# A change to a kernel

A Trainium2 kernel in raw Bass. Each change is traced through the code before it is run; then its result is given, and at the end why.

## The inputs

From the reference program:

~~~python
D_MODEL = 2048
BATCH = 1
SEQ = 256
DEPTH = 1
GRID_W = 64
CTX_LEN = 256
GLA_HEADS = 4
GLA_DK = 128
GLA_DV = 256
GLA_KEY_WIDTH = GLA_HEADS * GLA_DK
GLA_VAL_WIDTH = GLA_HEADS * GLA_DV
GATE_RANK = 16
GATE_TAU = 16.0
CHUNK = 64
FOURIER_GROUPS = 4
FOURIER_GROUP_DIM = 256
FOURIER_WIDTH = FOURIER_GROUPS * FOURIER_GROUP_DIM
N_BRANCHES = 2
D_FF = 4 * D_MODEL
N_MOD = 6
EPS = 1e-6
POS_TEMP = 10000.0
IN_SPLIT_WIDTHS = (GLA_KEY_WIDTH, GLA_KEY_WIDTH, GLA_VAL_WIDTH, GLA_VAL_WIDTH,
                   GATE_RANK, GATE_RANK, FOURIER_WIDTH, N_BRANCHES * D_MODEL)
IN_WIDTH = (2 * GLA_KEY_WIDTH + 2 * GLA_VAL_WIDTH + 2 * GATE_RANK
            + FOURIER_WIDTH + N_BRANCHES * D_MODEL)
HEAD_DIM = 128
D_MIX = D_MODEL
W_A = 6 * HEAD_DIM
W_B = 6 * HEAD_DIM
N_POOL_GROUPS = 4
POOL_WINDOWS = (2, 4, 8, 16)
G_C = HEAD_DIM
W_C = N_POOL_GROUPS * G_C
D_IN_TOT = 3 * W_A + 2 * W_B + W_C
K_SHORT = 3
K_CONFORMER = 31
K_FFN = 3
D_FF_2 = 5632
RMS_EPS = 1e-6
def setup_inputs(seed=0):
    out = dict(first_inputs(seed))
    for name, value in second_inputs(seed + 1).items():
        if name != "x":
            out[name + "_2"] = value
    return out
def setup_inputs(seed=0):
    import zlib
    import numpy as np
    out = dict(_drawn_inputs(seed))
    spreads = {}
    factors = {'ctx': 3.048,
     'c_ctx': 4.659,
     'norm1_g': 2.803,
     'b_lr_f': 7.175,
     'b_lr_b': 8.0,
     'gla_norm_g': 7.379,
     'conv_b_bias_2': 5.937,
     'ln_b_bias_2': 8.0,
     'conv_ffn_bias_2': 6.973,
     'norm2_g': 4.602}
    for name, (base, spread) in spreads.items():
        noise = np.random.default_rng([zlib.crc32(name.encode()), seed]).standard_normal(out[name].shape)
        drawn = base * np.exp(spread * noise) if base else spread * noise
        out[name] = __import__('jax').numpy.asarray(drawn.astype(out[name].dtype))
    for name, factor in factors.items():
        out[name] = (out[name] * factor).astype(out[name].dtype)
    return out
~~~

## The kernel

This version passes the check below. Parts that the changes do not touch are left out, as marked.

~~~python
import concourse.bass as bass
from concourse import mybir
from contextlib import ExitStack
P = 128
D = 2048
NT = 256
KT = D // P
GC = 512
NSLOT = 4
MODS = 6
HEADS, DK, DV = 4, 128, 256
KEYW, VALW, RANK = HEADS * DK, HEADS * DV, 16
# ... lines 13 to 29 left out
FT = FF2 // P
PROWS = [("c", KT), ("c_ctx", KT), ("b_mod", MODS * KT), ("norm1_g", KT), ("norm2_g", KT),
         ("final_norm_g", KT), ("norm_mix_pre_2", KT), ("norm_mix_post_2", KT), ("norm_ffn_pre_2", KT),
         ("norm_ffn_post_2", KT), ("gla_norm_g", DV // P), ("conv_a_w_2", 3 * TA),
# ... lines 34 to 37 left out
    COL[_name] = _n
    _n += _rows
NPARAM = _n
# ... lines 41 to 47 stand in the diff
    def inside(self, i, uses, frees):
        return Turns([a + i * uses for a in self.u], [a + i * b for a, b in zip(self.f, frees)])
    def passed(self, n, uses, frees):
        self.u = [a + n * uses for a in self.u]
        self.f = [a + n * b for a, b in zip(self.f, frees)]
def build(nc, ins, out):
# ... lines 54 to 57 left out
    with ctx:
# ... lines 59 to 72 left out
        hh = sb("hh", [P, KT, NT], f32r)
        hl = sb("hl", [P, KT, NT], f32r)
        tmp = sb("tmp", [P, 2, 4 * NT])
# ... lines 76 to 85 left out
        mpre = sb("mpre", [P, 2, 2, KT])
        mods = sb("mods", [P, 4 * KT])
        a2 = sb("a2", [P, KT])
        fixed = sb("fixed", [P, 4, 16])
        oss = sb("oss", [P, 2, 2 * HEADS])
        (stage_x, posT, ch, cl, lab, keb, tq, state, dft, mh, ml) = overlay(
            "region_a", 32768,
            [("stage_x", [P, 2, D], f32), ("posT", [P, KT, NT], f32)],
            [("ch", [P, KT, NT], f32r), ("cl", [P, KT, NT], f32r)],
            [("lab", [P, 2, KEYW], f32), ("keb", [P, 2, KEYW], f32), ("tq", [P, 2, KEYW], f32),
             ("state", [P, 2, HEADS, DV], f32), ("dft", [P, 2, 2 * NT], f32)],
            [("mh", [P, KT, NT], f32r), ("ml", [P, KT, NT], f32r)])
        (xT, kiT, qdT, sT, wlr, lrn, lrT, dec, con2, yfh, yfl, xT2) = overlay(
            "region_x", 16384,
            [("xT", [P, KT, NT], f32)],
# ... lines 101 to 104 left out
            [("xT2", [P, KT, NT], f32)])
        (stage_c, ctxT, csig, qn, kn, vn, un, ckn, cvn, oh, ol, sg, osb, pbuf, uT, cacc, yT, up1, up2, outn) = overlay(
            "region_b", 36864,
            [("stage_c", [P, 2, D], f32), ("ctxT", [P, KT, NT], f32),
             ("csig", [P, 2, KT], f32)],
# ... lines 110 to 114 left out
            [("yT", [P, KT, NT], f32), ("up1", [P, 4, NT], f32), ("up2", [P, 4, NT], f32)],
            [("outn", [P, 2, D], f32)])
        spill = nc.dram_tensor("spill", [P, KT * NT], f32, kind="Internal").ap()
# ... lines 118 to 125 left out
        tiles = lambda ap: ap.rearrange("p (t n) -> p t n", n=NT)
        pcol = lambda name, i=0, n=1: par[:, COL[name] + i:COL[name] + i + n]
        raw_full = [sem(f"raw_full{s}") for s in range(NSLOT)]
        hi_done = [sem(f"hi_done{s}") for s in range(NSLOT)]
        lo_done = [sem(f"lo_done{s}") for s in range(NSLOT)]
# ... lines 131 to 137 stand in the diff
            sg_a mt_ok mhi_ok mlo_ok x_back sg_v relu_ok rsq_ok hhi_ok hid_ok
            bsig_ok tap_ok a_ok mxh_ok mxl_ok pooled_ok pool_ps pool_sb pw_in ln_d ln_sq ln_ps ln_rt
            ln_z ln_sg vt_ok ct_ok cd_ok gs_ok gm_ok fhi_ok fid_ok gate_ok mrg_ok tap2_ok gu_ok out_ps out_sb stored""".split()
        S = {n: sem(n) for n in names}
# ... lines 142 to 152 left out
        def conv_hi(act, st, slots, width=GC, after3=False):
            for s, j, _ in pieces(slots):
                hi_piece(act, st, s, j, width, after3)
        def hi_piece(act, st, s, j, width=GC, after3=False):
# ... lines 157 to 160 left out
            if not (isinstance(st.u[o], int) and st.u[o] == 0):
                act.wait_ge(used[o], 2 * st.u[o] - 1 + j)
            if after3 and s == 1:
                act.wait_ge(used[s], 2 * st.u[s] - 1 + j)
            nc.scalar.activation(whi[:, r, :, 0:width], raw[:, s, 2 * j:2 * j + 2, 0:width],
                                 ACT.Copy).then_inc(hi_done[s], 1)
            if j == 1:
                st.u[s] = st.u[s] + 1
        def conv_lo(dve, st, slots, width=GC, behind=None):
            for s, j, _ in pieces(slots):
# ... lines 171 to 186 left out
        def group_done(eng, st, slots=4):
            eng.wait_ge(used[slots - 1], 2 * st.u[slots - 1])
        def mm_feature(pe, st, i, hi, lo, frees, slots=4, first=0, ntile=4, into=None, ready=None,
                       which=None, free=None):
            which = range(slots) if which is None else which
            if free:
                pe.wait_ge(*free)
            else:
                pe.wait_ge(acc_free[i], st.f[i])
            for n, s in enumerate(which):
                if ready:
                    ready(n)
                for j in range(2):
                    r = (2 * s + j) % 4
                    pe.wait_ge(lo_done[s], 2 * st.u[s] + j + 1)
                    for k in range(2):
                        kt = first + 4 * n + 2 * j + k
                        for t in range(ntile):
                            dst = acc[i][:, t * NT:(t + 1) * NT]
                            cols = slice(t * P, (t + 1) * P)
                            begin = kt == first and t % 2 == 0
                            nc.tensor.matmul(dst, whi[:, r, k, cols], hi[:, kt, :], start=begin, stop=False,
                                             skip_group_check=True)
                            nc.tensor.matmul(dst, whi[:, r, k, cols], lo[:, kt, :], start=False, stop=False,
                                             skip_group_check=True)
                            last = nc.tensor.matmul(dst, wlo[:, r, k, cols], hi[:, kt, :], start=False,
                                                    stop=kt == first + 4 * len(which) - 1,
                                                    skip_group_check=True)
                    last.then_inc(used[s], 1)
                st.u[s] = st.u[s] + 1
            st.f[i] = st.f[i] + frees
        def mod_piece(pe, st, i, s, j):
# ... lines 219 to 222 left out
            for k in range(2):
                kt = 4 * s + 2 * j + k
# ... lines 225 to 227 left out
            last.then_inc(used[s], 1)
# ... lines 229 to 232 left out
        def mod_turn(pe, n, i):
            pe.wait_ge(S["mrow_ok"], n + 1)
# ... lines 235 to 238 left out
        def mod_row(dve, st, i):
            group_done(dve, st)
            nc.vector.tensor_copy(mrow[:, :], acc[i][0:4, 0:GC]).then_inc(S["mrow_ok"], 1)
# ... lines 242 to 265 left out
        def mod_ticks_act(act, st, ticks, count):
            for _ in range(count):
                _, _, s, j = ticks.step()
# ... lines 269 to 277 left out
        def mm_token(pe, st, i, width, with_ctx, ready=None):
# ... lines 279 to 283 left out
            for s in range(4):
                if ready:
                    ready(s)
                for j in range(2):
                    r = (2 * s + j) % 4
                    pe.wait_ge(lo_done[s], 2 * st.u[s] + j + 1)
                    for k in range(2):
                        kt = 4 * s + 2 * j + k
# ... lines 292 to 299 left out
                    last.then_inc(used[s], 1)
# ... lines 301 to 319 left out
        def norm_squares(act, k, src):
            for q in range(4):
                n = 4 * k + q
                if n >= 2:
                    act.wait_ge(S["ms_ok"], n - 1)
                nc.scalar.activation(tiles(tmp[:, q % 2, :]), src[:, 4 * q:4 * q + 4, :], ACT.Square)\
                    .then_inc(S["sq_ok"], 1)
        def norm_sums(pe, k, bank):
            for q in range(4):
                pe.wait_ge(S["sq_ok"], 4 * k + q + 1)
                for t in range(4):
                    last = nc.tensor.matmul(bank[:, 0:NT], ones[:, :], tmp[:, q % 2, t * NT:(t + 1) * NT],
                                            start=q + t == 0, stop=q + t == 6)
                last.then_inc(S["ms_ok"], 1)
        def norm_root(act, k, bank, n=D, e=0):
            act.wait_ge(S["ms_ok"], 4 * k + 4)
            if k:
                act.wait_ge(S["rs_ok"], k)
            nc.scalar.activation(root[:, :], bank[:, 0:NT], ACT.Sqrt, bias=eps[:, e:e + 1],
                                 scale=1.0 / n).then_inc(S["rt_ok"], 1)
        def norm_rstd(dve, k):
            dve.wait_ge(S["rt_ok"], k + 1)
# ... lines 342 to 383 stand in the diff
            rows = tmp[:, 0, 0:NPB * P].rearrange("p (b n) -> p b n", b=NPB)
            for name, n in PROWS:
# ... lines 386 to 397 left out
            for c0, width, _ in TOKEN:
# ... lines 399 to 444 left out
        @block.gpsimd
        def _(pool):
            pool.wait_ge(S["xt_sb"], 4)
            pool.dma_start(spill, xT[:, :, :].rearrange("p t n -> p (t n)")).then_inc(S["spill_ok"], 16)
            pool.wait_ge(S["spill_ok"], 16)
            pool.wait_ge(S["lo_ok"], 4)
            for d, (w, b) in enumerate((("w_lr_f", "b_lr_f"), ("w_lr_b", "b_lr_b"))):
                pool.dma_start(wlr[0:RANK, d, :], ins[w]).then_inc(S["gla_in"], 16)
                pool.dma_start(wlr[RANK:RANK + 1, d, :], ins[b]).then_inc(S["gla_in"], 16)
# ... lines 454 to 460 stand in the diff
        @block.scalar
        def _(act):
# ... lines 463 to 472 left out
            nc.scalar.activation(csig[:, :, :], pcol("c", 0, 2 * KT).rearrange("p (v k) -> p v k", v=2),
                                 ACT.Sigmoid).then_inc(S["csig_ok"], 1)
            act.wait_ge(S["csil_ok"], 1)
            nc.scalar.activation(cv[:, :, 0:2], csil[:, :, :].rearrange("p v k -> p k v"), ACT.Copy)\
# ... lines 477 to 479 left out
            for q in range(4):
                act.wait_ge(S["xt_ps"], 5 + q)
                nc.scalar.activation(ctxT[:, 4 * q:4 * q + 4, :], tiles(mp[q % 2][:, :]), ACT.Copy)\
                    .then_inc(S["ct_sb"], 1)
            act.wait_ge(S["xt_sb"], 4)
            act.wait_ge(S["eps_ok"], 3)
            norm_squares(act, 0, xT)
            act.wait_ge(S["ct_sb"], 4)
            norm_squares(act, 1, ctxT)
            norm_root(act, 0, mp[0])
            norm_root(act, 1, mp[1])
            C = lambda *a, **k: conv_hi(act, *a, **k)
            with act.Fori(0, 3) as g:
                it = st.inside(g, 2, (0, 0))
                for b in range(2):
# ... lines 495 to 502 stand in the diff
                    group_done(act, st)
                    src = mp[n % 2][:, :].rearrange("p (t n) -> p t n", t=2)
                    if c0 == C_LR:
                        act.wait_ge(S["spill_ok"], 16)
# ... lines 507 to 509 left out
                        for t in range(2):
                            last = nc.scalar.activation(dst[:, t], src[:, t], ACT.Copy)
                    else:
                        dst = ckn[:, :, :] if c0 == C_K else cvn[:, :, c0 - C_V:c0 - C_V + GC]
                        last = nc.scalar.activation(dst, src, ACT.Copy)
# ... lines 515 to 519 left out
            for m, (src, d, t) in enumerate(SCANS):
# ... lines 521 to 527 left out
                nc.scalar.activation(tq[:, 0, :], tq[:, 0, :], ACT.Exp, scale=-1.0).then_inc(S["a_self"], 1)
# ... lines 529 to 543 left out
                if src:
                    act.wait_ge(S["qkT_ps"], l + 1)
                    nc.scalar.activation(kiT[:, :], mp[0][:, GC:2 * GC], ACT.Copy).then_inc(S["qkT_sb"], 1)
# ... lines 547 to 560 left out
            nc.scalar.activation(oss[:, 1, :], oss[:, 0, :], ACT.Sqrt, bias=eps[:, 0:1], scale=1.0 / DV)\
                .then_inc(S["ort_ok"], 1)
            for g in range(FGROUPS):
# ... lines 564 to 567 left out
                nc.scalar.activation(pbuf[:, :, 0:NT], pv[:, :, 0:NT], ACT.Copy)
                nc.scalar.activation(pbuf[:, :, NT:2 * NT], pv[:, :, NT:2 * NT], ACT.Copy, scale=-1.0)\
# ... lines 570 to 572 left out
                nc.scalar.activation(yfh[:, 2 * g:2 * g + 2, :], tiles(mp[1][:, 0:2 * NT]), ACT.Copy)\
                    .then_inc(S["yhi_ok"], 1)
                tick(T_FFT)
            for g in range(2):
                split_ahead(C, st)
                group_done(act, st)
                nc.scalar.activation(sg[:, 4 * g:4 * g + 4, :], tiles(acc[(7 + g) % 2][:, :]), ACT.Sigmoid)\
                    .then_inc(S["sg_a"], 1)
            for q in range(2):
                act.wait_ge(S["ot_ok"], q + 1)
                nc.scalar.activation(oh[:, 4 * q:4 * q + 4, :], tiles(tmp[:, q, :]), ACT.Copy)\
                    .then_inc(S["ohi_ok"], 1)
            act.wait_ge(S["olo_ok"], 2)
            with act.Fori(0, 4) as j:
                it = st.inside(j, 3, (0, 0))
                act.wait_ge(S["mlo_ok"], j + 1)
                for i in range(2):
                    split_ahead(C, it)
                    group_done(act, it)
# ... lines 592 to 598 stand in the diff
            with act.Fori(0, 4) as g:
                split_ahead(C, st.inside(g, 1, (0, 0)))
            st.passed(4, 1, (0, 0))
            all_read(act, F_OUT)
# ... lines 603 to 609 stand in the diff
                for g in range(4):
                    n = 4 * c + g
                    split_ahead(C, it)
                    group_done(act, it)
                    nc.scalar.activation(tmp[:, 0, :], acc[g % 2][:, :], ACT.Relu).then_inc(S["relu_ok"], 1)
                    act.wait_ge(S["rsq_ok"], n + 1)
                    nc.scalar.activation(mh[:, 4 * g:4 * g + 4, :], tiles(tmp[:, 1, :]), ACT.Copy)\
                        .then_inc(S["hhi_ok"], 1)
                for g in range(4):
                    split_ahead(C, it)
            st.passed(MLP_CHUNKS, 8, (0, 0))
            all_read(act, F_MLP)
            norm_squares(act, 3, xT2)
            norm_root(act, 3, mp[0])
# ... lines 624 to 630 stand in the diff
                    split_ahead(C, it)
            st.passed(2, 2, (0, 0))
            all_read(act, F_UB)
            nc.scalar.activation(uT[:, 24:30, :], uT[:, 24:30, :], ACT.Sigmoid).then_inc(S["bsig_ok"], 1)
            with act.Fori(0, 2) as g:
                it = st.inside(g, 2, (0, 0))
                for b in range(2):
                    split_ahead(C, it)
            st.passed(2, 2, (0, 0))
            split_ahead(C, st, width=C2_B - 4 * GC)
            tf = tmp[:, :, :].rearrange("p a n -> p (a n)")
            act.wait_ge(S["a_ok"], 1)
            nc.scalar.activation(mh[:, 0:TA, :], uT[:, 12:12 + TA, :], ACT.Copy).then_inc(S["mxh_ok"], 1)
            act.wait_ge(S["pool_ps"], 1)
            for t in range(TC):
                last = nc.scalar.activation(uT[:, 30 + t, :], mp[0][:, t * NT:(t + 1) * NT], ACT.Copy,
                                            scale=pcol("pool_scale_2", t))
            last.then_inc(S["pool_sb"], 1)
            act.wait_ge(S["pool_sb"], 1)
            nc.scalar.activation(mh[:, TA + TB:KT, :], uT[:, 30:34, :], ACT.Copy).then_inc(S["mxh_ok"], 1)
# ... lines 651 to 654 left out
            nc.scalar.activation(root[:, :], mp[1][:, GC:GC + NT], ACT.Sqrt, bias=eps[:, 1:2], scale=1.0 / WB)\
                .then_inc(S["ln_rt"], 1)
            act.wait_ge(S["ln_d"], 2)
            for t in range(TB):
                last = nc.scalar.activation(uT[:, 24 + t, :], uT[:, 24 + t, :], ACT.Identity,
                                            bias=pcol("ln_b_bias_2", t), scale=pcol("ln_b_gain_2", t))
# ... lines 661 to 665 left out
            nc.scalar.activation(mh[:, TA:TA + TB, :], uT[:, 24:30, :], ACT.Copy).then_inc(S["mxh_ok"], 1)
            with act.Fori(0, 4) as g:
                split_ahead(C, st.inside(g, 1, (0, 0)))
            st.passed(4, 1, (0, 0))
            all_read(act, F_OUT2)
            norm_squares(act, 5, yT)
            norm_root(act, 5, mp[0])
# ... lines 673 to 679 stand in the diff
                    split_ahead(C, it, **(kw if v else {}))
                    group_done(act, it)
                    up = (up1, up2)[v]
                    for t in range(4):
                        col = 16 * c + 4 * p + t + FT * v
                        last = nc.scalar.activation(
                            up[:, t, :], acc[v][:, t * NT:(t + 1) * NT], ACT.Identity,
                            bias=par[:, ds(COL["conv_ffn_bias_2"] + col, 1)],
                            scale=par[:, ds(COL["conv_ffn_w_2"] + 4 * FT + col, 1)])
                    last.then_inc(S["ct_ok"], 1)
                    act.wait_ge(S["cd_ok"], 2 * n + v + 1)
                    if v == 0:
                        nc.scalar.activation(tiles(tmp[:, 0, :]), up1[:, :, :], ACT.Sigmoid)\
                            .then_inc(S["gs_ok"], 1)
                    else:
                        act.wait_ge(S["gm_ok"], n + 1)
                        nc.scalar.activation(mh[:, 4 * p:4 * p + 4, :], tiles(tmp[:, 1, :]), ACT.Copy)\
                            .then_inc(S["fhi_ok"], 1)
            with act.Fori(0, 2) as c:
# ... lines 699 to 701 left out
                for g in range(4):
                    split_ahead(C, it)
# ... lines 704 to 706 left out
            for g in range(4):
                split_ahead(C, st, slots=3, last=g == 3, after3=True)
# ... lines 709 to 712 left out
        def _(dve):
            st = Turns()
            seen = [0]
            def own(ins):
# ... lines 717 to 724 stand in the diff
            conv_lo(dve, st, (0, 1))
            dve.wait_ge(S["par_ps"], 1)
# ... lines 727 to 729 left out
            nc.vector.tensor_tensor(csil[:, :, :], pcol("c", 0, 2 * KT).rearrange("p (v k) -> p v k", v=2),
# ... lines 731 to 735 left out
            C = lambda *a, **k: conv_lo(dve, *a, **k)
            def mod_evac(it, n, i):
                C(it, (2, 3))
                if not isinstance(n, int) or n:
                    mod_out(dve, n - 1, 1 - i)
                C(it, (0, 1))
# ... lines 742 to 745 left out
            for q in range(4):
                dve.wait_ge(S["xt_ps"], q + 1)
                nc.vector.tensor_tensor(xT[:, 4 * q:4 * q + 4, :], tiles(mp[q % 2][:, :]),
# ... lines 749 to 757 left out
            all_read(dve, (4, 4))
            for v in range(2):
# ... lines 760 to 767 stand in the diff
                split_ahead(C, st, width=width, nwidth=NEXT_W[n])
                group_done(dve, st)
# ... lines 770 to 785 left out
            dve.wait_ge(S["spill_ok"], 16)
# ... lines 787 to 789 left out
            for m, (src, d, t) in enumerate(SCANS):
# ... lines 791 to 843 left out
            for t in range(2):
                for h in range(HEADS):
                    n = t * HEADS + h
                    part = osb[:, t, h * DV:(h + 1) * DV]
                    last = nc.vector.tensor_scalar(part, part, oss[:, 0, n:n + 1], None, ALU.mult)
            last.then_inc(S["ons_ok"], 1)
            for g in range(FGROUPS):
                tick(T_FFT)
                dve.wait_ge(S["yhi_ok"], g + 1)
                nc.vector.tensor_tensor(yfl[:, 2 * g:2 * g + 2, :], tiles(mp[1][:, 0:2 * NT]),
# ... lines 854 to 858 left out
            for g in range(2):
                split_ahead(C, st)
                group_done(dve, st)
                i = (7 + g) % 2
                dve.wait_ge(S["sg_a"], g + 1)
                nc.vector.tensor_tensor(sg[:, 4 * g:4 * g + 4, :], tiles(acc[i][:, :]),
                                        sg[:, 4 * g:4 * g + 4, :], ALU.mult).then_inc(S["sg_v"], 1)
            dve.wait_ge(S["sg_v"], 2)
            for q in range(2):
                dve.wait_ge(S["oT_ps"], q + 1)
                for t in range(4):
                    i = 4 * q + t
                    last = nc.vector.scalar_tensor_tensor(
                        tmp[:, q, t * NT:(t + 1) * NT], mp[q][:, t * NT:(t + 1) * NT],
                        pcol("gla_norm_g", i % 2), sg[:, i, :], ALU.mult, ALU.mult)
                last.then_inc(S["ot_ok"], 1)
            for q in range(2):
                dve.wait_ge(S["ohi_ok"], q + 1)
                nc.vector.tensor_tensor(ol[:, 4 * q:4 * q + 4, :], tiles(tmp[:, q, :]),
                                        oh[:, 4 * q:4 * q + 4, :].bitcast(f32), ALU.subtract)\
                    .then_inc(S["olo_ok"], 1)
# ... lines 880 to 893 stand in the diff
                nc.vector.tensor_tensor(ml[:, ds(4 * j, 4), :], tiles(tmp[:, 0, :]),
                                        mh[:, ds(4 * j, 4), :].bitcast(f32), ALU.subtract)\
                    .then_inc(S["mlo_ok"], 1)
            st.passed(4, 3, (0, 0))
            def add_scaled(i, base, gate):
                for t in range(4):
                    x = xT2[:, ds(base + t, 1), :].rearrange("p a n -> p (a n)")
                    last = nc.vector.scalar_tensor_tensor(x, acc[i][:, t * NT:(t + 1) * NT],
                                                          mods[:, ds(gate + base + t, 1)], x,
# ... lines 903 to 905 left out
            with dve.Fori(0, 2) as g:
                it = st.inside(g, 2, (0, 0))
                for b in range(2):
                    split_ahead(C, it)
                    group_done(dve, it)
                    add_scaled(1 - b, 8 * g + 4 * b, 0).then_inc(acc_free[1 - b], 1)
            st.passed(2, 2, (0, 0))
# ... lines 913 to 919 stand in the diff
                    n = 4 * c + g
                    split_ahead(C, it)
                    group_done(dve, it)
                    dve.wait_ge(S["relu_ok"], n + 1)
                    nc.vector.scalar_tensor_tensor(tmp[:, 1, :], acc[g % 2][:, :], 0.0, tmp[:, 0, :],
                                                   ALU.max, ALU.mult).then_inc(S["rsq_ok"], 1)
                    dve.wait_ge(S["hhi_ok"], n + 1)
                    nc.vector.tensor_tensor(ml[:, 4 * g:4 * g + 4, :], tiles(tmp[:, 1, :]),
                                            mh[:, 4 * g:4 * g + 4, :].bitcast(f32), ALU.subtract)\
                        .then_inc(S["hid_ok"], 1)
                for g in range(4):
                    split_ahead(C, it)
                    group_done(dve, it)
                    add_scaled(g % 2, 4 * g, 3 * KT).then_inc(acc_free[g % 2], 1)
            st.passed(MLP_CHUNKS, 8, (0, 0))
            norm_rstd(dve, 3)
            dve.wait_ge(S["rs_ok"], 4)
            dve.wait_ge(S["ms_ok"], 16)
            for q in range(4):
                own(nc.vector.tensor_tensor(tiles(tmp[:, q % 2, :]), xT2[:, 4 * q:4 * q + 4, :], rbc(3),
                                            ALU.mult))
                for t in range(4):
                    last = nc.vector.tensor_scalar(xT2[:, 4 * q + t, :], tmp[:, q % 2, t * NT:(t + 1) * NT],
# ... lines 943 to 949 stand in the diff
                    split_ahead(C, it)
                    group_done(dve, it)
                    nc.vector.tensor_copy(uT[:, ds(3 * TA + 8 * g + 4 * b, 4), :], tiles(acc[b][:, :]))\
# ... lines 953 to 956 left out
            def tap(i, sh):
# ... lines 958 to 960 left out
                if sh == KCONV:
                    dve.wait_ge(S["tap_ok"], done + KCONV + 1)
                    ins = nc.vector.tensor_tensor(tile(24), cacc[:, 0, :], cacc[:, 1, :], ALU.add)
                else:
                    dve.wait_ge(S["tap_ok"], done + max(sh, 1))
                    w = par[:, ds(COL["conv_b_w_2"] + TB * (KCONV - 1 - sh) + i, 1)]
                    part = cacc[:, sh % 2, sh:NT]
                    if sh == 0:
                        ins = nc.vector.tensor_scalar(part, x, w, par[:, ds(COL["conv_b_bias_2"] + i, 1)],
                                                      ALU.mult, ALU.add)
                    elif sh == 1:
                        nc.vector.memset(cacc[:, 1, 0:1], 0.0)
                        ins = nc.vector.tensor_scalar(part, x[:, 0:NT - 1], w, None, ALU.mult)
                    else:
                        ins = nc.vector.scalar_tensor_tensor(part, x[:, 0:NT - sh], w, part, ALU.mult, ALU.add)
                ins.then_inc(S["tap_ok"], 1)
            def taps(g, n0):
                piece = [0]
                def add():
                    for n in range(n0 + 6 * piece[0], n0 + 6 * piece[0] + 6):
# ... lines 981 to 1015 left out
            for g in range(TC):
# ... lines 1017 to 1020 left out
                part = dst[:, g, :]
# ... lines 1022 to 1025 left out
            for g in range(TC):
                w = 2 << g
                part = (pa, pb)[g % 2][:, g, :]
# ... lines 1029 to 1045 left out
            nc.vector.tensor_tensor(uT[:, 24:30, :], uT[:, 24:30, :], rbc(1, TB), ALU.mult)\
                .then_inc(S["ln_d"], 1)
            dve.wait_ge(S["ln_sg"], 1)
            nc.vector.tensor_tensor(uT[:, 24:30, :], uT[:, 24:30, :],
                                    tmp[:, :, :].rearrange("p a n -> p (a n)")[:, 0:2 * WB]
# ... lines 1051 to 1054 left out
            with dve.Fori(0, 2) as g:
                it = st.inside(g, 2, (0, 0))
                for b in range(2):
                    split_ahead(C, it)
                    group_done(dve, it)
                    nc.vector.tensor_copy(yT[:, ds(8 * g + 4 * b, 4), :], tiles(acc[1 - b][:, :]))\
                        .then_inc(acc_free[1 - b], 1)
            st.passed(2, 2, (0, 0))
            def norm_add(k, name, sem_ok):
                norm_rstd(dve, k)
                dve.wait_ge(S["rs_ok"], k + 1)
                for q in range(4):
                    own(nc.vector.tensor_tensor(tiles(tmp[:, q % 2, :]), yT[:, 4 * q:4 * q + 4, :], rbc(k),
                                                ALU.mult))
                    for t in range(4):
                        x = xT2[:, 4 * q + t, :]
                        last = nc.vector.scalar_tensor_tensor(x, tmp[:, q % 2, t * NT:(t + 1) * NT],
                                                              pcol(name, 4 * q + t), x, ALU.mult, ALU.add)
                    last.then_inc(sem_ok, 1)
# ... lines 1074 to 1080 stand in the diff
                    group_done(dve, it)
                    up = (up1, up2)[v]
# ... lines 1083 to 1094 left out
                    if v == 0:
                        dve.wait_ge(S["gs_ok"], n + 1)
                        nc.vector.tensor_tensor(up1[:, :, :], up1[:, :, :], tiles(tmp[:, 0, :]), ALU.mult)\
                            .then_inc(S["gu_ok"], 1)
                    else:
                        dve.wait_ge(S["gu_ok"], n + 1)
                        dve.wait_ge(S["cd_ok"], 2 * n + 2)
                        nc.vector.tensor_tensor(tiles(tmp[:, 1, :]), up1[:, :, :], up2[:, :, :], ALU.mult)\
                            .then_inc(S["gm_ok"], 1)
                        dve.wait_ge(S["fhi_ok"], n + 1)
                        nc.vector.tensor_tensor(ml[:, 4 * p:4 * p + 4, :], tiles(tmp[:, 1, :]),
                                                mh[:, 4 * p:4 * p + 4, :].bitcast(f32), ALU.subtract)\
                            .then_inc(S["fid_ok"], 1)
            def down_add(g, n):
                y = yT[:, 4 * g:4 * g + 4, :]
                nc.vector.tensor_tensor(y, tiles(acc[g % 2][:, :]), y, ALU.add)\
# ... lines 1111 to 1134 left out
        def _(pe):
# ... lines 1136 to 1169 left out
            pe.wait_ge(S["eps_ok"], 3)
# ... lines 1171 to 1176 left out
                    mm_mod(it, 2 * g + 2 + b, b)
            st.passed(3, 2, (1, 1))
# ... lines 1179 to 1185 stand in the diff
            stc = 0
            ticks = Ticks()
            tick = lambda count: mod_ticks_pe(pe, st, ticks, count)
            for m, (src, d, t) in enumerate(SCANS):
# ... lines 1190 to 1215 left out
                if src:
                    pe.wait_ge(S["qk_ok"], l + 1)
                    for x in range(2):
                        for h in range(HEADS):
                            last = nc.tensor.transpose(mp[0][:, x * GC + h * P:x * GC + (h + 1) * P],
                                                       tmp[:, 1, x * GC + h * P:x * GC + (h + 1) * P], ident)
# ... lines 1222 to 1235 left out
                for ci in range(2):
# ... lines 1237 to 1251 left out
                                                    stop=True, skip_group_check=True)
                        stc += 1
# ... lines 1254 to 1259 stand in the diff
                else:
                    pe.wait_ge(S["o_ok"], 4)
# ... lines 1262 to 1271 left out
                for dt in range(2):
                    for part in range(2):
                        for t in range(2):
                            c0 = part * NT + dt * P
                            last = nc.tensor.matmul(mp[1][:, dt * NT:(dt + 1) * NT], dft[:, t, c0:c0 + P],
                                                    pbuf[:, t, part * NT:(part + 1) * NT],
                                                    start=part + t == 0, stop=part + t == 2)
# ... lines 1279 to 1281 left out
            for g in range(2):
                mm_feature(pe, st, (7 + g) % 2, hh, hl, 0)
# ... lines 1284 to 1292 left out
            pe.wait_ge(S["olo_ok"], 2)
            with pe.Fori(0, 4) as j:
# ... lines 1295 to 1305 stand in the diff
                it = st.inside(g, 2, (1, 1))
                for b in range(2):
                    mm_feature(pe, it, 1 - b, mh, ml, 1, ready=merged)
            st.passed(2, 2, (1, 1))
            norm_sums(pe, 2, mp[0])
# ... lines 1311 to 1317 stand in the diff
                               ready=(lambda s: pe.wait_ge(S["hid_ok"], 4 * c + s + 1)) if g == 0 else None)
            st.passed(MLP_CHUNKS, 8, (2, 2))
            norm_sums(pe, 3, mp[0])
            pe.wait_ge(S["rt_ok"], 4)
            norm_sums(pe, 4, mp[0])
# ... lines 1323 to 1329 stand in the diff
            for t in range(TB):
                last = nc.tensor.matmul(mp[1][:, 0:NT], ones[:, :], uT[:, 24 + t, :], start=t == 0,
# ... lines 1332 to 1335 left out
            pe.wait_ge(S["rt_ok"], 5)
# ... lines 1337 to 1341 left out
            for t in range(TB):
                last = nc.tensor.matmul(mp[1][:, GC:GC + NT], ones[:, :],
                                        tmp[:, t // 4, (t % 4) * NT:(t % 4 + 1) * NT], start=t == 0,
# ... lines 1345 to 1347 left out
            with pe.Fori(0, 2) as g:
                it = st.inside(g, 2, (1, 1))
                for b in range(2):
                    mm_feature(pe, it, 1 - b, mh, ml, 1)
            st.passed(2, 2, (1, 1))
            norm_sums(pe, 5, mp[0])
            pe.wait_ge(S["rt_ok"], 6)
            norm_sums(pe, 6, mp[0])
# ... lines 1356 to 1362 stand in the diff
                               free=(S["cd_ok"], 2 * (4 * c + pairs) - 1 + g) if g < 2 else None,
                               ready=(lambda s: pe.wait_ge(S["fid_ok"], 4 * c + s + 1)) if g == 0 else None)
# ... lines 1365 to 1369 left out
            for q in range(4):
# ... lines 1371 to 1373 left out
                elif q == 0:
                    pe.wait_ge(S["rt_ok"], 8)
                for t in range(2):
                    for f in range(4):
                        last = nc.tensor.transpose(mp[q % 2][:, t * GC + f * P:t * GC + (f + 1) * P],
                                                   xT2[:, 4 * q + f, t * P:(t + 1) * P], ident)
                last.then_inc(S["out_ps"], 1)
def constants():
# ... lines 1382 to 1389 left out
    con2 = np.zeros((P, 4 * P + 2), np.float32)
    for n, m in enumerate((s <= q, s >= q, s > q, s < q)):
# ... lines 1392 to 1430 left out
~~~

## The check

Each version is built for the chip and then run in the instruction-level simulator with its race detector on. The run must end, and the outputs must be finite and agree with the reference within bounds. A version can fail by a data race, a semaphore race, a deadlock, NaN or inf, wrong values, a read of memory that it has not written, or a refusal by the build. The simulator fills memory that was never written with NaN and refuses most reads of bytes that still belong to an earlier tile. The race detector takes semaphore waits and drains, with what follows from them, as order. Queue order serves between TensorE's matmuls and transposes, except in the row-tile case below; on another engine it does not order a compute instruction's write after an earlier compute instruction's read, whatever the distance. It also counts as data races, when nothing orders them, two engines on one PSUM bank and 32-partition quadrant, reads included; two matmuls from different row tiles of one tiling mode into one bank and quadrant; and two Pool instructions in which different Q7 cores both read or both write the same 16 partitions, the cores being counted from each operand's start partition. A wait on an engine's compute instruction covers its earlier compute instructions. Most reads of SBUF or PSUM bytes last written under another tensor's name are refused, padding included.

## Change 1, to the kernel above

~~~diff
--- before.py
+++ after.py
@@ -41,7 +41,6 @@
 NPB = -(-NPARAM // P)
 NPDMA = sum((COL[n] + r - 1) // P - COL[n] // P + 1 for n, r in PROWS)
 NCON = P + 4 * 16 + 2
-NORMS_BEFORE = [2, 2, 3, 5, 7]
 class Turns:
     def __init__(self, u=(0, 0, 0, 0), f=(0, 0)):
         self.u, self.f = list(u), list(f)
@@ -131,7 +130,7 @@
         used = [sem(f"used{s}") for s in range(NSLOT)]
         acc_free = [sem(f"acc_free{i}") for i in range(2)]
         names = """par_in con_in x_in ctx_in par_ps par_sb csig_ok csil_ok chi_ok cv_ok xt_ps xt_sb ct_sb
-            sq_ok ms_ok rt_ok rs_ok tm_ok t2_ok hi_ok lo_ok mod_a mod_b eps_ok spill_ok gla_in mrow_ok
+            sq_ok ms_ok rt_ok rs_ok tm_ok t2_ok hi_ok lo_ok mod_a mod_b eps_ok spill_ok gla_in dft_in mrow_ok
             mT_ps nat_v a_self v_self
             lrT_ps lrT_sb z_ps ln_ok la_ok cum_ps kexp_ok qexp_ok ke_ok qk_ok qkT_ps qkT_sb sc_ps sc_sb u_ps
             st_ok o_ok oss_ok ort_ok ons_ok oT_ps ot_ok ohi_ok olo_ok p_ps p_sb y_ps yhi_ok ylo_ok
@@ -342,42 +341,45 @@
             nc.vector.reciprocal(rstd[:, k % 2, :], root[:, :]).then_inc(S["rs_ok"], 1)
         def rbc(k, n=4):
             return rstd[:, k % 2:k % 2 + 1, :].to_broadcast([P, n, NT])
-        def apply_dve(dve, a, k, src, lo, hi):
-            def times(q):
-                n = 4 * a + q
-                if q == 0:
-                    dve.wait_ge(S["rs_ok"], k + 1)
-                    dve.wait_ge(S["ms_ok"], 4 * NORMS_BEFORE[a])
+        def apply_dve(dve, n0, norms, jobs):
+            def times(i):
+                n = n0 + i
+                src, k, hi, lo, q = jobs[i]
+                if i == 0:
+                    dve.wait_ge(S["rs_ok"], norms)
+                    dve.wait_ge(S["ms_ok"], 4 * norms)
                 if n >= 2:
                     dve.wait_ge(S["lo_ok"], n - 1)
-                nc.vector.tensor_tensor(tiles(tmp[:, q % 2, :]), src[:, 4 * q:4 * q + 4, :], rbc(k),
+                nc.vector.tensor_tensor(tiles(tmp[:, n % 2, :]), src[:, 4 * q:4 * q + 4, :], rbc(k),
                                         ALU.mult).then_inc(S["tm_ok"], 1)
-            def rest(q):
-                dve.wait_ge(S["hi_ok"], 4 * a + q + 1)
-                nc.vector.tensor_tensor(lo[:, 4 * q:4 * q + 4, :], tiles(tmp[:, q % 2, :]),
+            def rest(i):
+                n = n0 + i
+                src, k, hi, lo, q = jobs[i]
+                dve.wait_ge(S["hi_ok"], n + 1)
+                nc.vector.tensor_tensor(lo[:, 4 * q:4 * q + 4, :], tiles(tmp[:, n % 2, :]),
                                         hi[:, 4 * q:4 * q + 4, :].bitcast(f32),
                                         ALU.subtract).then_inc(S["lo_ok"], 1)
             times(0)
-            for q in range(4):
-                if q < 3:
-                    times(q + 1)
-                rest(q)
-        def apply_act(act, a, hi, scale, shift):
-            for q in range(4):
-                n = 4 * a + q
+            for i in range(len(jobs)):
+                if i + 1 < len(jobs):
+                    times(i + 1)
+                rest(i)
+        def apply_act(act, n0, jobs):
+            for i, (hi, scale, shift, q) in enumerate(jobs):
+                n = n0 + i
                 act.wait_ge(S["tm_ok"], n + 1)
                 for t in range(4):
                     kt = 4 * q + t
-                    part = tmp[:, q % 2, t * NT:(t + 1) * NT]
+                    part = tmp[:, n % 2, t * NT:(t + 1) * NT]
                     last = nc.scalar.activation(part, part, ACT.Identity,
                                                 bias=shift(kt) if shift else 0.0, scale=scale(kt))
                 last.then_inc(S["t2_ok"], 1)
                 act.wait_ge(S["t2_ok"], n + 1)
-                nc.scalar.activation(hi[:, 4 * q:4 * q + 4, :], tiles(tmp[:, q % 2, :]), ACT.Copy)\
+                nc.scalar.activation(hi[:, 4 * q:4 * q + 4, :], tiles(tmp[:, n % 2, :]), ACT.Copy)\
                     .then_inc(S["hi_ok"], 1)
-        def h_ready(pe, a, n=1):
+        def h_ready(pe, n0, per=1):
             def wait(s):
-                pe.wait_ge(S["lo_ok"], 4 * (a + n - 1) + s + 1)
+                pe.wait_ge(S["lo_ok"], n0 + per * (s + 1))
             return wait
         @block.sync
         def _(sp):
@@ -454,7 +456,7 @@
             pool.dma_start(con2[:, :], ins["con2"]).then_inc(S["gla_in"], 16)
             pool.wait_ge(S["nat_v"], 4)
             pool.dma_start(dft[:, :, :], ins["dft"].rearrange("(t p) n -> p t n", p=P))\
-                .then_inc(S["gla_in"], 16)
+                .then_inc(S["dft_in"], 16)
             pool.wait_ge(S["mlo_ok"], 5)
             pool.dma_start(xT2[:, :, :].rearrange("p t n -> p (t n)"), spill).then_inc(S["x_back"], 16)
             pool.dma_start(pw[:, :, :], ins["pool_w_2"].rearrange("(g p) d -> p g d", p=P)).then_inc(S["pw_in"], 16)
@@ -495,8 +497,9 @@
                     split_ahead(C, it)
             st.passed(3, 2, (0, 0))
             act.wait_ge(S["mod_a"], 1)
-            apply_act(act, 0, hh, lambda kt: mpre[:, 0, 1, kt:kt + 1], lambda kt: mpre[:, 0, 0, kt:kt + 1])
-            apply_act(act, 1, ch, lambda kt: mpre[:, 1, 1, kt:kt + 1], lambda kt: mpre[:, 1, 0, kt:kt + 1])
+            first = [(hi, lambda kt, v=v: mpre[:, v, 1, kt:kt + 1], lambda kt, v=v: mpre[:, v, 0, kt:kt + 1])
+                     for v, hi in enumerate((hh, ch))]
+            apply_act(act, 0, [(*job, q) for q in range(4) for job in first])
             for n, (c0, width, cw) in enumerate(TOKEN):
                 split_ahead(C, st, width=width, nwidth=NEXT_W[n])
                 if cw:
@@ -592,7 +595,7 @@
                     nc.scalar.activation(tmp[:, i, :], acc[1 - i][:, :], ACT.Sigmoid)\
                         .then_inc(S["gate_ok"], 1)
                 split_ahead(C, it)
-                act.wait_ge(S["mt_ok"], j + 2)
+                act.wait_ge(S["mt_ok"], j + 1)
                 nc.scalar.activation(mh[:, ds(4 * j, 4), :], tiles(tmp[:, 0, :]), ACT.Copy)\
                     .then_inc(S["mhi_ok"], 1)
             st.passed(4, 3, (0, 0))
@@ -603,7 +606,8 @@
             norm_squares(act, 2, xT2)
             norm_root(act, 2, mp[0])
             act.wait_ge(S["mod_b"], 1)
-            apply_act(act, 2, hh, lambda kt: a2[:, kt:kt + 1], lambda kt: mods[:, KT + kt:KT + kt + 1])
+            apply_act(act, 8, [(hh, lambda kt: a2[:, kt:kt + 1], lambda kt: mods[:, KT + kt:KT + kt + 1], q)
+                               for q in range(4)])
             act.wait_ge(S["lo_ok"], 12)
             with act.Fori(0, MLP_CHUNKS) as c:
                 it = st.inside(c, 8, (0, 0))
@@ -624,7 +628,7 @@
             act.wait_ge(S["vt_ok"], 4)
             norm_squares(act, 4, xT2)
             norm_root(act, 4, mp[0])
-            apply_act(act, 3, hh, lambda kt: pcol("norm_mix_pre_2", kt), None)
+            apply_act(act, 12, [(hh, lambda kt: pcol("norm_mix_pre_2", kt), None, q) for q in range(4)])
             with act.Fori(0, 2) as g:
                 it = st.inside(g, 2, (0, 0))
                 for b in range(2):
@@ -673,7 +677,7 @@
             act.wait_ge(S["vt_ok"], 8)
             norm_squares(act, 6, xT2)
             norm_root(act, 6, mp[0])
-            apply_act(act, 4, hh, lambda kt: pcol("norm_ffn_pre_2", kt), None)
+            apply_act(act, 16, [(hh, lambda kt: pcol("norm_ffn_pre_2", kt), None, q) for q in range(4)])
             act.wait_ge(S["lo_ok"], 20)
             def ffn_pair(it, c, p, n, **kw):
                 for v in range(2):
@@ -717,8 +721,8 @@
                 ins.then_inc(S["v_self"], 1)
                 seen[0] += 1
                 dve.wait_ge(S["v_self"], seen[0])
-            for name in ("mt_ok", "mlo_ok", "tap_ok"):
-                dve.sem_inc(S[name], 1)
+            for name, n in (("mrg_ok", 2), ("mlo_ok", 1), ("tap_ok", 1)):
+                dve.sem_inc(S[name], n)
             nc.vector.memset(ones[:, :], 1.0).then_inc(S["eps_ok"], 1)
             nc.vector.memset(eps[:, 0:1], EPS).then_inc(S["eps_ok"], 1)
             nc.vector.memset(eps[:, 1:2], LN_EPS).then_inc(S["eps_ok"], 1)
@@ -760,8 +764,7 @@
                 last = nc.vector.scalar_tensor_tensor(mpre[:, v, 1, :], mpre[:, v, 1, :], 1.0,
                                                       pcol("norm1_g", 0, KT), ALU.add, ALU.mult)
             last.then_inc(S["mod_a"], 1)
-            apply_dve(dve, 0, 0, xT, hl, hh)
-            apply_dve(dve, 1, 1, ctxT, cl, ch)
+            apply_dve(dve, 0, 2, [job for q in range(4) for job in ((xT, 0, hh, hl, q), (ctxT, 1, ch, cl, q))])
             dve.wait_ge(S["spill_ok"], 16)
             nc.vector.memset(lrn[:, :, :, RANK:RANK + 1], 1.0)
             for n, (c0, width, cw) in enumerate(TOKEN):
@@ -880,14 +883,17 @@
             all_read(dve, F_MOD)
             with dve.Fori(0, 4) as j:
                 it = st.inside(j, 3, (0, 0))
-                for _ in range(3):
+                for _ in range(2):
                     split_ahead(C, it)
-                group_done(dve, it)
-                dve.wait_ge(S["gate_ok"], 2 * j + 2)
+                C(it, (2, 3))
                 for i in range(2):
+                    dve.wait_ge(used[2 * i + 1], 2 * it.u[2 * i + 1])
+                    dve.wait_ge(S["gate_ok"], 2 * j + 1 + i)
                     nc.vector.tensor_tensor(tmp[:, i, :], acc[1 - i][:, :], tmp[:, i, :], ALU.mult)\
                         .then_inc(S["mrg_ok"], 1)
-                dve.wait_ge(S["mrg_ok"], 2 * j + 2)
+                    if i == 0:
+                        C(it, (0, 1))
+                dve.wait_ge(S["mrg_ok"], 2 * j + 2 + 2)
                 nc.vector.tensor_tensor(tmp[:, 0, :], tmp[:, 0, :], tmp[:, 1, :], ALU.add)\
                     .then_inc(S["mt_ok"], 1)
                 dve.wait_ge(S["mhi_ok"], j + 1)
@@ -913,7 +919,7 @@
             nc.vector.scalar_tensor_tensor(a2[:, :], mods[:, 2 * KT:3 * KT], 1.0, pcol("norm2_g", 0, KT),
                                            ALU.add, ALU.mult).then_inc(S["mod_b"], 1)
             norm_rstd(dve, 2)
-            apply_dve(dve, 2, 2, xT2, hl, hh)
+            apply_dve(dve, 8, 3, [(xT2, 2, hh, hl, q) for q in range(4)])
             with dve.Fori(0, MLP_CHUNKS) as c:
                 it = st.inside(c, 8, (0, 0))
                 for g in range(4):
@@ -943,7 +949,7 @@
                                                    pcol("final_norm_g", 4 * q + t), None, ALU.mult)
                 last.then_inc(S["vt_ok"], 1)
             norm_rstd(dve, 4)
-            apply_dve(dve, 3, 4, xT2, hl, hh)
+            apply_dve(dve, 12, 5, [(xT2, 4, hh, hl, q) for q in range(4)])
             with dve.Fori(0, 2) as g:
                 it = st.inside(g, 2, (0, 0))
                 for b in range(2):
@@ -1074,7 +1080,7 @@
             norm_add(5, "norm_mix_post_2", S["vt_ok"])
             own(nc.vector.memset(yT[:, :, :], 0.0))
             norm_rstd(dve, 6)
-            apply_dve(dve, 4, 6, xT2, hl, hh)
+            apply_dve(dve, 16, 7, [(xT2, 6, hh, hl, q) for q in range(4)])
             def ffn_pair(it, c, p, n):
                 for v in range(2):
                     split_ahead(C, it)
@@ -1179,7 +1185,7 @@
             mod_turn(pe, 7, 1)
             for n, (c0, width, cw) in enumerate(TOKEN):
                 mm_token(pe, st, n % 2, width, cw, ready=h_ready(pe, 0, 2) if n == 0 else None)
-            pe.wait_ge(S["gla_in"], 96)
+            pe.wait_ge(S["gla_in"], 80)
             pe.wait_ge(S["nat_v"], 4)
             pe.wait_ge(acc_free[1], st.f[1])
             pe.wait_ge(acc_free[0], st.f[0])
@@ -1254,6 +1260,7 @@
                     last.then_inc(S["u_ps"], 1)
                     tick(T_STATE)
             tick(T_ONORM)
+            pe.wait_ge(S["dft_in"], 16)
             for g in range(FGROUPS):
                 if g:
                     pe.wait_ge(S["p_sb"], g)
@@ -1295,11 +1302,11 @@
                 it = st.inside(j, 3, (0, 0))
                 for i in range(2):
                     pe.wait_ge(S["sg_v"], 2)
-                    mm_feature(pe, it, 1 - i, hh, hl, 0, free=(S["mt_ok"], j + 1))
+                    mm_feature(pe, it, 1 - i, hh, hl, 0, free=(S["mrg_ok"], 2 * j + 1 + i))
                 mm_feature(pe, it, 1, yfh, yfl, 0, which=(0, 1), free=(S["gate_ok"], 2 * j + 1))
                 mm_feature(pe, it, 0, oh, ol, 0, which=(2, 3), free=(S["gate_ok"], 2 * j + 2))
             st.passed(4, 3, (0, 0))
-            pe.wait_ge(S["mt_ok"], 5)
+            pe.wait_ge(S["mrg_ok"], 2 + 8)
             def merged(s):
                 pe.wait_ge(S["mlo_ok"], s + 2)
             with pe.Fori(0, 2) as g:
@@ -1311,7 +1318,7 @@
             with pe.Fori(0, MLP_CHUNKS) as c:
                 it = st.inside(c, 8, (2, 2))
                 for g in range(4):
-                    mm_feature(pe, it, g % 2, hh, hl, 0, ready=h_ready(pe, 2),
+                    mm_feature(pe, it, g % 2, hh, hl, 0, ready=h_ready(pe, 8),
                                free=(S["rsq_ok"], 4 * c + g - 1) if g >= 2 else None)
                 for g in range(4):
                     mm_feature(pe, it, g % 2, mh, ml, 1, free=(S["rsq_ok"], 4 * c + g + 3) if g < 2 else None,
@@ -1323,7 +1330,7 @@
             with pe.Fori(0, 4) as g:
                 it = st.inside(g, 2, (1, 1))
                 for b in range(2):
-                    mm_feature(pe, it, b, hh, hl, 1, ready=h_ready(pe, 3))
+                    mm_feature(pe, it, b, hh, hl, 1, ready=h_ready(pe, 12))
             st.passed(4, 2, (1, 1))
             mm_feature(pe, st, 0, hh, hl, 1, ntile=2)
             pe.wait_ge(S["tap_ok"], (KCONV + 1) * TB + 1)
@@ -1356,7 +1363,7 @@
             def ffn(it, c, pairs, slots):
                 for p in range(pairs):
                     for v in range(2):
-                        mm_feature(pe, it, v, hh, hl, 0, ready=h_ready(pe, 4),
+                        mm_feature(pe, it, v, hh, hl, 0, ready=h_ready(pe, 16),
                                    free=(S["cd_ok"], 2 * (4 * c + p) - 1 + v) if p else None)
                 for g in range(4):
                     mm_feature(pe, it, g % 2, mh, ml, 1, slots=slots,
~~~

### Trace

1. The hunks, in order.
 - `NORMS_BEFORE` goes.
 - Semaphore `dft_in` is added.
 - `apply_dve` and `apply_act` take job lists with a base `n0`, and `h_ready` takes a base `n0`. They touch `tmp[:, n % 2]`, `tm_ok`, `t2_ok`, `hi_ok`, `lo_ok`.
 - Pool: the `dft` DMA increments `dft_in`.
 - Act: the first apply is interleaved over `hh` and `ch`; the merge waits `mt_ok` at `j + 1`; the later applies are rewritten with bases 8, 12, 16.
 - DVE: seeds become `mrg_ok` 2, `mlo_ok` 1, `tap_ok` 1; the first apply is interleaved over `xT` and `ctxT`; the merge loop multiplies each accumulator as soon as it is ready; the later applies are rewritten.
 - PE: `gla_in` at 80, `dft_in` at 16, accumulator frees through `mrg_ok`, new `h_ready` bases.

2. Job signatures. DVE jobs are `(xT, 0, hh, hl, q), (ctxT, 1, ch, cl, q)`, unpacked as `src, k, hi, lo, q`. Act jobs are `(*job, q)` with `hi, scale, shift`, and `v=v` binds each lambda. Both lists run x q0, ctx q0, x q1, ctx q1, ..., ctx q3, so job n names the same tile on both engines. The order agrees.

3. Is `tmp[:, n % 2]` reused safely? `times(n)` waits `lo_ok >= n - 1`, which is `rest(n - 2)`. That rest waited `hi_ok >= n - 1`, so Act's in-place work and copy of job n-2 have ended. For n=2 the wait is 1, for n=5 it is 4, for n=7 it is 6. DVE issues `times(i + 1)` before `rest(i)`, so `times(i + 1)` needs `rest(i - 1)`, already issued: no cycle. At n=0 and 1 the squares may still be in `tmp`; `ms_ok >= 8` closes that. `rs_ok >= 2` covers both rows of `rstd`. The two old calls were adjacent and the second needed norm 1, so both reciprocals precede them.

4. Later bases. 8 with norms 3, 12 with 5, 16 with 7 equal the old `4 * a` and `4 * NORMS_BEFORE[a]` for a=2, 3, 4. Eight first jobs leave `lo_ok` at 8, then 12, 16, 20, matching Act's `lo_ok` 12 and 20. `h_ready(pe, 8)` waits 9 to 12. These agree.

5. First token group: `h_ready(pe, 0, 2)` waits 2, 4, 6, 8 for s=0..3. At s, both the hh tile and the ch tile of quarter s have been written. Closed.

6. Who else counts `lo_ok` in the first apply, now that its values mean other tiles? Pool does, on an unchanged line: `pool.wait_ge(S["lo_ok"], 4)`, before the DMAs into `wlr` and then `con2`. Those two live in `region_x`, the 16384-byte overlay whose first member is `xT`. Previously value 4 was the fourth `rest` over `xT`, so every `xT` read had ended. Now value 4 is `rest(3)`, which is ctx q1.

7. Which `xT` reads precede `rest(3)`? DVE issues times(0), times(1), rest(0), times(2), rest(1), times(3), rest(2), times(4), rest(3), times(5), rest(4), times(6), rest(5). The `xT` reads are jobs 0, 2, 4, 6. At `lo_ok` 4, times(4), which is x q2, has ended. times(6), which is x q3, has not been issued: it waits `lo_ok >= 5`. It reads `xT[:, 12:16, :]`, bytes 12288 to 16383 of the region.

8. Do the Pool writes reach those bytes? The overlay's member list is left out, but the unpacking order is kiT, qdT, sT, wlr, lrn, lrT, dec, con2. `kiT` takes 512 fp32 columns, 2048 bytes; `qdT` and `sT` by their roles are taken as at least the same, 2048 each, and `wlr` is `[.., 2, KEYW]`, 4096 bytes. That ends at 10240 or later. `lrn` holds at least 4 x 17 fp32, 272 bytes, giving at least 10512. `con2` has `4 * P + 2` columns, 2056 bytes, so even with nothing for `lrT` and `dec` it would end at 12568 or later, past 12288. A transposed gate input in `lrT` puts `con2` higher still. The exact offsets are not printed, yet under these sizes `con2` meets x q3.

9. Does anything else hold the `con2` DMA until times(6)? Pool's waits before it are `xt_sb` 4, `spill_ok` 16 and `lo_ok` 4; the `nat_v` wait comes after it. `spill_ok` covers only the spill's own read of `xT`. Nothing orders `con2`'s write after times(6), and nothing makes DVE wait for `gla_in` before it. The write and the DVE read of `xT` are unordered. On the timeline, job 6 starts only after the Act work of job 4, four activations and a copy over 1024 columns, while Pool can issue its five small DMAs meanwhile. The write may therefore land first, in which case the read also sees bytes of another name.

10. `gla_in`: 2 x 2 DMAs plus `con2` make 5 x 16 = 80, as PE waits. `dft` gives `dft_in` 16, waited before the first FFT matmul. Closed.

11. Merge, PE side. `mrg_ok` starts at 2. At j=0 the waits are 1 and 2, met by the seed. At j=1 they are 3 and 4: the first multiply (of acc[1]) gives 3, and the second (of acc[0]) gives 4, matching order `1 - i`. At j=3 they are 7 and 8. After the loop 10 equals 2 + 8. Sound.

12. Merge, DVE side. After two `split_ahead` calls and `C(it, (2, 3))`, slots 0,1 and 2,3 stand at three groups, if `split_ahead` converts (2,3) then the next (0,1) as its name suggests. `used[1]` at 6 above its count at the iteration's start then ends the yf half, and `used[3]` at 6 above its own the o half. `C(it, (0, 1))` after the first multiply restores the lead. Act's next sigmoid into `tmp` waits `mlo_ok >= j + 1`, with seed 1 meaning j finished merges, so `tmp` is safe. The sum's wait `2 * j + 4` counts both products plus the seed. `mt_ok`, without seed, reaches j+1. No cycle is seen.

13. Weighing. The merge, counts and `tmp` rotation hold. The one fault is Pool's stale threshold: `lo_ok` 4 no longer means that `xT` has been read, and `con2` is written over quarter 3 with no order against DVE. That is an unordered pair on every schedule. The alternative report, a refused read of renamed bytes, depends on the DMA landing early. The forecast is a data race, with the uncertainty in the unprinted offsets.

Verdict before the run: it fails with a data race (chance of passing: 6 in 100).

### Result

The version failed with a data race.

~~~text
RaceCondition: Single-core race (core 0)
READ(xT) without proper synchronization with prior op WRITE(con2) that updates gla_in to 80, but this READ only waited on gla_in >= 0. The prior op is SDMA packets on SWDGE queue 0 (qPoolDynamic) engines 0,1,2,3,4,5,6,7,8,9,10,11,12,13,14,15 (#5 on engine 0).
Prior Instruction I-1128 :  PL DMACopy out=[dt.float32@con2_set:[[514, 128], [1, 514]]] in=[dt.float32@in_con2_set:[[514, 128], [1, 514]]] queue=qPoolDynamic mode=Copy oob_is_err=True cce_op=AluOpType.bypass single_packet=False ant_dge_precooked=False  update:S[gla_in]+=16
Current Instruction I-4135 : DVE TensorTensor wait:S[lo_ok]>=5 out=[dt.float32@tmp_set:[[2048, 128], [1, 1024]]] in=[dt.float32@xT_set+3072:[[4096, 128], [1, 1024]], dt.float32@rstd_set:[[512, 128], [0, 4], [1, 256]]] op=AluOpType.mult  update:S[tm_ok]++1
~~~

## Trying a fix

Steps 6 to 9 found this fault. I-1128 is the `con2` DMA, the fifth, taking `gla_in` to 80; I-4135 is times(6), waiting `lo_ok` >= 5 and reading `xT` at +3072, quarter 3. Pool's unchanged threshold of 4 must become 7, the count of rest(6).

~~~diff
--- before.py
+++ after.py
@@ -450,5 +450,5 @@
             pool.dma_start(spill, xT[:, :, :].rearrange("p t n -> p (t n)")).then_inc(S["spill_ok"], 16)
             pool.wait_ge(S["spill_ok"], 16)
-            pool.wait_ge(S["lo_ok"], 4)
+            pool.wait_ge(S["lo_ok"], 7)
             for d, (w, b) in enumerate((("w_lr_f", "b_lr_f"), ("w_lr_b", "b_lr_b"))):
                 pool.dma_start(wlr[0:RANK, d, :], ins[w]).then_inc(S["gla_in"], 16)
~~~

`lo_ok` 7 comes from rest(6), which waits for Act's copy of job 6 and so follows times(6), the last `xT` read in the first apply. DVE reaches 8 without needing `gla_in`, so the later wait makes no cycle. PE's 80 and `dft_in` 16 keep their counts. The remaining risk is a fault in the merge loop or a left-out line, hidden until now; the counts recounted there hold. Chance of passing: 86 in 100.

The patched version passed the check.

The run confirms that 7 clears the race and that no second fault was behind it; the patched version was not run on a chip. The patch cures the fault: the DMAs now follow the last `xT` read. The try was wrong to say that the threshold must become 7. DVE issues times(6) before rest(5), so the count of 6 already covers that read, because a wait on an engine's compute instruction covers its earlier compute instructions; 6 was not run. The patch gives up the chance for the four `wlr` DMAs and `con2` to start before rest(6) has ended, and the part of that delay after rest(5) is not needed for the race. A second wait just before `con2` might suffice, but that rests on left-out offsets. No hunk was tested alone.

## Why change 1 failed

The rule is the check's: semaphore waits make order, and a wait on an engine's compute instruction covers its earlier compute instructions. The Trainium skill's architecture page agrees that engines synchronise only through semaphores and that unsynced access is a real hazard. Before the change, value 4 followed all four `xT` quarters, which protected these lines. A chip could be harmed: a `con2` that lands before times(6) reads quarter 3 puts constants into the normalised x. The report shows the missing order, not which access comes first. Not run on a chip.

The trace in hindsight. Steps 6, 7 and 9 decided it, and they hold. Step 8 rested on left-out member lines, guessing `qdT`, `sT` and `lrn`; the message settles its doubt, since it reports `con2` against the last quarter of `xT`. Step 12 guessed at `split_ahead`, whose body is left out. The patched version keeps the merge, the `dft_in` wait and the new bases, so the check accepts those together. The trace named no second fault, and the run showed none.

To carry over. When a loop that increments a shared semaphore is interleaved with another job list, recheck every unchanged wait on it, including one on another queue that releases overlaid memory. Ask which read the old threshold now covers.
